# A change to a kernel

A Trainium2 kernel in raw Bass. Each change is traced through the code before it is run; then its result is given, and at the end why.

## The inputs

From the reference program:

~~~python
D_MODEL = 1024
BATCH = 1
SEQ = 512
DEPTH = 2
EPS = 1e-6
DA_HEADS = 8
DA_QK_DIM = 64
DA_V_DIM = 2 * DA_QK_DIM
DA_WIDTH = DA_HEADS * DA_V_DIM
Q_BLOCK = 128
ML_HEADS = 4
ML_QK_DIM = 128
ML_V_DIM = 256
ML_WIDTH = ML_HEADS * ML_V_DIM
ML_CHUNK = 128
CONV_WIDTH = 4
SG_GROUPS = 8
SG_CHUNK = 128
SG_WIDTH = 2 * D_MODEL
SG_GROUP_DIM = SG_WIDTH // SG_GROUPS
EVEN_SIZES = (
    DA_HEADS * 2 * DA_QK_DIM,
    DA_HEADS * 2 * DA_QK_DIM,
    DA_WIDTH,
    DA_WIDTH,
    2 * ML_HEADS * ML_QK_DIM,
    ML_WIDTH,
    ML_HEADS,
    ML_HEADS,
    ML_WIDTH,
    ML_WIDTH,
)
EVEN_IN = sum(EVEN_SIZES)
ODD_SIZES = (SG_WIDTH, SG_WIDTH, SG_WIDTH)
ODD_IN = sum(ODD_SIZES)
DEPTH_2 = 1
N_META = 16
CONV_WIDTH_2 = 3
D_CONV = D_MODEL
CONV_GROUPS = 16
SB_HEAD_DIM = 64
SB_HEADS = 16
D_ATTN = SB_HEADS * SB_HEAD_DIM
N_BRANCH = 2
D_IN = 3 * D_CONV + 3 * D_ATTN + N_BRANCH * D_MODEL
D_FF = 2816
RMS_EPS = 1e-6
_drawn_inputs = setup_inputs
def setup_inputs(seed=0):
    out = dict(first_inputs(seed))
    for name, value in second_inputs(seed + 1).items():
        if name != "x":
            out[name + "_2"] = value
    return out
def setup_inputs(seed=0):
    import zlib
    import numpy as np
    out = dict(_drawn_inputs(seed))
    spreads = {}
    factors = {'l0_b_igate': 64.0,
     'l0_conv_b': 3.16,
     'l0_lambda_q2': 5.565,
     'l0_lambda_k2': 27.493,
     'b_gate_2': 8.0,
     'l0_lambda_q1': 64.0,
     'l0_lambda_k1': 64.0}
    for name, (base, spread) in spreads.items():
        noise = np.random.default_rng([zlib.crc32(name.encode()), seed]).standard_normal(out[name].shape)
        drawn = base * np.exp(spread * noise) if base else spread * noise
        out[name] = __import__('jax').numpy.asarray(drawn.astype(out[name].dtype))
    for name, factor in factors.items():
        out[name] = (out[name] * factor).astype(out[name].dtype)
    return out
~~~

## The kernel

This version passes the check below. Parts that the changes do not touch are left out, as marked.

~~~python
import math
from contextlib import ExitStack
import concourse.bass as bass
from concourse import mybir
ALU = mybir.AluOpType
ACT = mybir.ActivationFunctionType
F32 = mybir.dt.float32
F32R = mybir.dt.float32r
BF16 = mybir.dt.bfloat16
AX_X = mybir.AxisListType.X
P = 128
EPS = 1e-6
# ... lines 13 to 18 stand in the diff
    return (const + NSLOT - 1) % NSLOT, const // NSLOT + (per // NSLOT) * it
def need(eng, sem, n):
    if not (isinstance(n, int) and n <= 0):
        eng.wait_ge(sem, n)
# ... lines 23 to 41 left out
):
    _, T, D = x.shape
    KD = D // P
    NT = T // P
    NM = meta_tokens_2.shape[0]
# ... lines 47 to 49 left out
    TA = TF - A0
    QD = l0_lambda_q1.shape[0]
    HD = D // (2 * QD)
    HM = l0_b_igate.shape[0]
    KW = l0_conv_w.shape[0]
# ... lines 55 to 60 left out
    G_0 = 0
    D_0 = G_0 + 1
    M_0 = D_0 + 4 * HD
# ... lines 64 to 87 left out
        for name, src in rows:
# ... lines 89 to 92 left out
    with ExitStack() as ctx:
# ... lines 94 to 102 left out
        def sb(reg, name, shape, dt=F32):
            n = 2 if dt == BF16 else 4
            for s in shape[1:]:
                n *= s
            t = nc.alloc_sbuf_tensor_at(name, shape, dt, offset=reg[1])
            reg[1] += (n + 31) // 32 * 32
            assert reg[1] <= reg[2] + 31, (name, reg)
            return t
        def again(reg, skip=0):
            return [reg[0], reg[0] + skip, reg[2]]
        const = region(4960 + 4 * P + 64 + 4 * NM)
        ident = sb(const, "ident", [P, P])
        ones = sb(const, "ones", [P, P])
# ... lines 116 to 121 left out
        half = sb(const, "half", [P, 8])
# ... lines 123 to 126 left out
        n_rs = sb(const, "n_rs", [P, 2 * NT])
# ... lines 128 to 137 left out
        ms = sb(const, "ms", [P, 8])
# ... lines 139 to 157 left out
        A = region(2 * KD * TA * 4)
        B = region(2 * KD * TA * 4)
        W = region(nc.sbuf_usable_end - place[0] - 64)
        gains, scaled, gained = {}, {}, {}
        def junction(q, reg):
            gains[q] = sb(reg, f"gains{q}", [P, 2, D])
            gained[q] = sb(reg, f"gained{q}", [P, D])
# ... lines 165 to 173 stand in the diff
        gmeta = sb(b_, "gmeta", [NM, D])
        xmeta = sb(b_, "xmeta", [NM, D])
        JUNCTION_BYTES = 5 * D * 4
        AT_W = (W[2] - W[0] - JUNCTION_BYTES) // 32 * 32
        junction(1, again(W, AT_W))
        gains[2], gained[2], scaled[2] = gains[1], gained[1], scaled[1]
        junction(3, again(B, KF * T * 4 - (A[2] - A[0])))
        gains[4], gained[4], scaled[4] = gains[3], gained[3], scaled[3]
        y_hi = sb(again(A), "y_hi", [P, 2 * KD, T], F32R)
        y_lo = sb(again(B), "y_lo", [P, 2 * KD, T], F32R)
        b_ = again(B, (2 * KD - 2) * T * 4)
        r_nm = sb(b_, "r_nm", [GROWS, T], F32R)
        r_iw = sb(b_, "r_iw", [GROWS, T], F32R)
        r_mt = sb(again(A, (2 * KD - 1) * T * 4), "r_mt", [GROWS, T], F32R)
        a_ = again(A, KD * T * 4)
        gate = sb(a_, "gate", [2 * HM, T])
        gi = sb(a_, "gi", [HM, T])
        gf = sb(a_, "gf", [HM, T])
# ... lines 192 to 197 stand in the diff
        ga = sb(b_, "ga", [HM, T])
        gm = sb(b_, "gm", [HM, T])
        gw = sb(b_, "gw", [HM, T])
        w_ = again(W)
# ... lines 202 to 224 left out
        m_cvin, m_to = turns(("m_cvin", [P, 2, T + 4]), ("m_to", [P, 2, T]))
        m_cvo, m_tr = turns(("m_cvo", [P, 2, T]), ("m_tr", [P, 2, T]))
# ... lines 227 to 230 left out
        m_vT, m_h = turns(("m_vT", [P, 2, T]), ("m_h", [P, 2, T]))
# ... lines 232 to 241 left out
        b_ = again(B)
# ... lines 243 to 307 left out
        pj = bank("pj", 2)
        zz = bank("zz", 2)
        tr = bank("tr", 2)
        tt, rb = tr[:, 0:1, :], tr[:, 1:2, :]
        oa = bank("oa", 2)
        oo, aux = oa[:, 0:1, :], oa[:, 1:2, :]
# ... lines 314 to 324 left out
        S = sems("setup", "rows_in first_in meta_in zeros consts ones turned copied lam_step meta_step")
        N = sems("norm", "done summed power1 gained residual squared power2 scaled turned rounded split eps")
        gains_in = [sem(f"gains_in{q}") for q in range(5)]
        G = sems("gates", "copied moved_f step")
        DA = sems("diff", "qk v vturned vtok tanh zs scores nmax exp probs turned probsT pv square o sums mean power "
                          "diag spread y yhi ylo")
        ML = sems("mlstm", "conv_in conv silu_t qk v vturned vtok kturned ktok rows spread dmask enm products weights "
                           "update state den num tanh_o h square sums mean power diag spread_r tanh_z zs y yhi "
                           "ylo")
        SV = sems("spatial", "loaded masked turned half gelu sums mean power")
        SU = sems("gating", "gelu tanh z scaled mixed y yhi ylo")
        MX = sems("mix", "half q k v b c x g conv vturned vtok z log w a turned probsT pv o ychi yclo pc "
# ... lines 337 to 345 left out
        FF = sems("ffn", "half u conv gelu y yhi ylo")
        out_stored = sem("out_stored")
        DIFF_COLS = (0, D, 2 * D, 3 * D)
        MQ, MK, MV, MG = 4 * D, 4 * D + HM * P, 5 * D, 6 * D
        MO = MG + 2 * HM
        MZ = MO + D
        MIX_COLS = (3 * D, 4 * D, 5 * D, 0, D, 2 * D, 6 * D, 7 * D)
        HALF = [slice(0, TA // 2), slice(TA // 2, TA)]
# ... lines 354 to 359 stand in the diff
            return slice(t * P, (t + 1) * P)
        def weight_tile(w, c, r0=0):
            return w[r0:r0 + KD * P, bass.ds(c, P)].rearrange("(k p) n -> p k n", p=P)
        def weight_rows(w, r, c0=0):
            return w[bass.ds(r, P), c0:c0 + D].rearrange("p (m n) -> p m n", n=P)
        def column(name, k=0):
            r, at = col[name]
            return cols[r][:, bass.ds(at + k, 1)]
        block = ctx.enter_context(nc.Block())
        @block.sync
        def _(sp):
            for t in range(NT):
                sp.dma_start(h[:, t, :], x[0, t * P:(t + 1) * P, :]).then_inc(x_in[t], 16)
            def fetch(n, it, per, src):
                slot, _ = weight_slot(n, it, per)
                sp.wait_ge(lo_done, n + per * it + 1)
                sp.dma_start(raw[:, slot], src).then_inc(raw_in[slot], 16)
# ... lines 377 to 419 left out
            for t in range(NT):
                sp.wait_ge(N["residual"], 3 * NT + t + 1)
# ... lines 422 to 424 left out
        def _(pool):
# ... lines 426 to 445 left out
            for r in (1, 2):
                for name, src in ROWS[r]:
                    a = col[name][1]
                    pool.dma_start(vrow[a:a + src.shape[0], r, :], src).then_inc(S["rows_in"], 16)
            pool.dma_start(mt[:, :], meta_tokens_2).then_inc(S["meta_in"], 16)
            pool.dma_start(gmeta[:, :], g_pre_mix_2[0].partition_broadcast(NM)).then_inc(S["meta_in"], 16)
            def power(mean, done, n):
                pool.wait_ge(mean, n)
                pool.tensor_tensor(rstd[:, 0:NT], ms[:, 0:NT], half[:, 0:NT], ALU.pow).then_inc(done, 1)
            eps = Chain(pool, N["eps"])
            def row_power(ready, n, dst, src, done):
# ... lines 457 to 459 left out
                pool.tensor_tensor(dst, src, half[0:rows, 0:width], ALU.pow).then_inc(done, 1)
# ... lines 461 to 465 left out
            pool.wait_ge(S["ones"], 1)
# ... lines 467 to 496 left out
        def _(act):
            link = Chain(act, act_chain)
            def split(n, it=0, per=0):
                slot, turn = weight_slot(n, it, per)
                act.wait_ge(raw_in[slot], 16 * turn + 16)
                act.wait_ge(tile_done, n + per * it + 1)
                act.activation(w_hi[:, slot], raw[:, slot], ACT.Copy).then_inc(hi_done, 1)
            def finished(n, it=0, per=0):
                act.wait_ge(tile_done, n + per * it + NSLOT + 1)
# ... lines 506 to 508 left out
            def sum_row(q, t):
                if t < NT - 1:
                    act.wait_ge(N["done"], (NT - 1) * (q - 1) + t + 1)
                else:
                    act.wait_ge(tile_done, {1: V_0, 2: P_0, 3: F_0, 4: N_0 + KF}[q] + NSLOT)
                if q == 4 and t >= 2:
                    act.wait_ge(N["summed"], NT * (q - 1) + t - 1)
                act.activation(scaled[q][:, t % 2, :], rows_of[q][t][:].rearrange("p b n -> p (b n)"), ACT.Square,
                               scale=D ** -0.5, accum_out=n_ms[:, t:t + 1]).then_inc(N["summed"], 1)
            def square_row(q, t):
# ... lines 519 to 526 stand in the diff
                for b in range(2):
                    act.activation(x_hi[:, b * (KD // 2):(b + 1) * (KD // 2), NM + t * P:NM + (t + 1) * P],
# ... lines 529 to 555 stand in the diff
            split(G_0 + AHEAD)
            finished(G_0)
            act.activation(gate[:], pj[0:2 * HM, 0, :], ACT.Copy).then_inc(G["copied"], 1)
            act.wait_ge(G["copied"], 1)
            act.dma_start(gf[:], gate[HM:2 * HM, :]).then_inc(G["moved_f"], 16)
            act.wait_ge(S["meta_step"], SETUP_META["turned"])
            act.activation(x_hi[:, :, 0:NM], rb[:, 0, 0:KD * NM].rearrange("p (k t) -> p k t", k=KD),
                           ACT.Copy).then_inc(S["meta_step"], 1)
# ... lines 564 to 578 left out
            def softmax(hd, qt):
                j, n = hd * NT + qt, (qt + 1) * P
                act.wait_ge(DA["nmax"], j + 1)
                need(act, DA["probs"], j)
# ... lines 583 to 588 stand in the diff
                        softmax(hd - 2, NT - 1)
                    if b > 0 and prev:
# ... lines 591 to 596 stand in the diff
                    if b == 3 and prev2:
# ... lines 598 to 603 stand in the diff
                        if prev2:
                            act.wait_ge(DA["scores"], (hd - 1) * NT)
                        finished(D_0 + b, hd, 4)
                        act.activation((qT, kT)[b][:, par, :], pj[:, bk, :], ACT.Copy).then_inc(DA["qk"], 1)
                    elif b == 2:
                        if prev:
                            act.wait_ge(DA["vturned"], hd)
                        finished(D_0 + b, hd, 4)
                        act.activation(vT[:], pj[:, bk, :], ACT.Copy).then_inc(DA["v"], 1)
                    else:
# ... lines 614 to 616 left out
                        act.activation(tz[:], pj[:, bk, :], ACT.Tanh, scale=0.5).then_inc(DA["tanh"], 1)
# ... lines 618 to 625 left out
            head(HD + 1, 1, proj=False, prev=False)
            def ml_tail(hd):
                for v in range(2):
                    act.wait_ge(ML["y"], hd * 2 + (v + 1))
                    act.activation(y_hi[:, bass.ds(hd * 2 + (KD + v), 1), :], m_y[:, v:v + 1, :],
                                   ACT.Copy).then_inc(ML["yhi"], 1)
            def ml_head(hd, tail=True):
                def begin(b):
# ... lines 634 to 659 stand in the diff
                    ins = act.activation(m_kd[:, 1, c, :], zz[:, 0, ch], ACT.Exp,
# ... lines 661 to 668 stand in the diff
                    act.activation(m_to[:, v, :], bk(4 + v), ACT.Tanh, scale=0.5).then_inc(ML["tanh_o"], 1)
                begin(6)
                finished(M_0 + 6, hd, 8)
                act.activation(m_tr[:, 0, :], bk(6), ACT.Tanh, scale=0.5).then_inc(ML["tanh_z"], 1)
                begin(7)
                for v in range(2):
                    act.wait_ge(ML["h"], hd * 2 + (v + 1))
                    act.activation(m_sq[:, v, :], m_h[:, v, :], ACT.Square).then_inc(ML["square"], 1)
# ... lines 677 to 682 stand in the diff
            split(O_0 + AHEAD)
            ml_tail(HM - 1)
# ... lines 685 to 690 left out
            act.wait_ge(ML["ylo"], 2 * HM)
# ... lines 692 to 709 left out
            def v_half(p):
                for t in range(NT):
                    if t < NT - 1:
                        act.wait_ge(SV["half"], (NT - 1) * p + t + 1)
# ... lines 714 to 727 left out
            def round_y(f):
                act.wait_ge(SU["y"], f + 1)
                act.activation(s_hi[:, bass.ds(f, 1), :], yb[:].unsqueeze(1), ACT.Copy).then_inc(SU["yhi"], 1)
            def uz(f, i, c, prev=True):
# ... lines 732 to 735 left out
                act.activation(ub[:], pj[:, (U_0 + c) % 2, :], ACT.Gelu_apprx_tanh).then_inc(SU["gelu"], 1)
                split(U_0 + c + 1 + AHEAD, i, 4)
                finished(U_0 + c + 1, i, 4)
                act.activation(zt[:], pj[:, (U_0 + c + 1) % 2, :], ACT.Tanh, scale=0.5).then_inc(SU["tanh"], 1)
# ... lines 740 to 782 left out
            def take(t, p, par, hf, first, src=None):
                src = pj[:, hf, :] if src is None else src
# ... lines 785 to 802 left out
                else:
                    g = t - 6
                    ins = act.activation(gates[:, g, bass.ds(p, 1), HALF[hf]], pj[:, hf:hf + 1, 0:HN], ACT.Tanh,
                                         scale=0.5, bias=hbg[:, bass.ds(p + g * KD, 1)])
# ... lines 807 to 869 left out
            for k in range(KD):
                act.wait_ge(MX["conv"], NP)
                act.activation(c_hi[:, k, :], yc[:, k, :], ACT.Copy).then_inc(MX["ychi"], 1)
# ... lines 873 to 875 left out
            for f in range(KD):
                split(A_0 + f + AHEAD)
                act.wait_ge(MX["pa"], 3 * f + 3)
                act.activation(m_hi[:, f, :], gates[:, 1, f, :], ACT.Copy).then_inc(MX["mhi"], 1)
# ... lines 880 to 897 left out
            def first_ups():
                for f in range(2):
                    if f == 1:
                        round_row(3, NT - 1)
                    act.wait_ge(FF["half"], f + 1)
                    act.activation(f_u[:, f, HALF[0]], FIRST_UP[f][0][:, 0:HN], ACT.Copy).then_inc(FF["u"], 1)
                for f in range(2):
                    finished(F_0 + 2 * f)
                    act.activation(f_u[:, f, HALF[1]], FIRST_UP[f][1][:, 0:HN], ACT.Copy).then_inc(FF["u"], 1)
# ... lines 907 to 911 left out
            def up(f, i, c):
# ... lines 913 to 915 left out
                for hf in range(2):
                    if hf == 0:
                        act.wait_ge(FF["half"], f + 1)
                    else:
                        finished(F_0 + c, i, 4)
                    act.activation(f_u[:, par, HALF[hf]], pj[:, hf, 0:HN], ACT.Copy).then_inc(FF["u"], 1)
# ... lines 922 to 928 left out
            def round_f(k, c):
# ... lines 930 to 932 left out
                act.activation(f_hi[:, c % NSLOT, :], yf[:, bass.ds(k, 1), :].rearrange("p a t -> p (a t)"),
                               ACT.Copy).then_inc(FF["yhi"], 1)
# ... lines 935 to 950 left out
        def _(pe):
            pe.sem_inc(tile_done, NSLOT)
            def product(n, it, per, dst, hi, lo, first=True, last=True, middle=None, ready=None):
                slot, _ = weight_slot(n, it, per)
                pe.wait_ge(lo_done, n + per * it + NSLOT + 1)
                for k in range(KD):
                    if k == KD // 2 and middle:
                        middle()
                    if ready:
                        ready(k)
                    pe.matmul(dst, w_hi[:, slot, k, :], hi(k), start=(first and k == 0), stop=False)
                    pe.matmul(dst, w_hi[:, slot, k, :], lo(k), start=False, stop=False)
                    ins = pe.matmul(dst, w_lo[:, slot, k, :], hi(k), start=False, stop=(last and k == KD - 1))
                ins.then_inc(tile_done, 1)
            def xh(k):
                return x_hi[:, k, NM:TF]
            def xl(k):
                return x_lo[:, k, NM:TF]
            def turn_row(q, t):
# ... lines 970 to 976 stand in the diff
                pe.matmul(rb[:, 0, :], ones_r[:], hi[:], start=True, stop=False)
                pe.wait_ge(diag, 2 * n)
                pe.matmul(rb[:, 0, :], ones_r[:], lo[:], start=False, stop=True).then_inc(done, 1)
            def abreast(ready, products):
                pe.wait_ge(lo_done, products[-1][0] + NSLOT + 1)
                for k in range(KD):
                    ready(k)
                    for n, dst, hi, lo, tok, done in products:
# ... lines 985 to 1028 left out
            def through(n, pairs, hi, lo, k, at):
                slot, _ = weight_slot(n, 0, 0)
                pe.wait_ge(lo_done, n + NSLOT + 1)
                for t in range(NT):
# ... lines 1033 to 1038 stand in the diff
                turn_row(0, t)
            pe.wait_ge(*x_ready(0, 1))
            halves0 = [slice(NM, NM + T // 2), slice(NM + T // 2, TF)]
# ... lines 1042 to 1051 left out
            ins.then_inc(S["turned"], 1)
# ... lines 1053 to 1056 left out
            pe.wait_ge(S["meta_step"], SETUP_META["scaled"])
# ... lines 1058 to 1061 left out
            pe.matmul(aux[:, 0, 8:10], ones[0:1, :], lamd[:], start=True, stop=True).then_inc(S["lam_step"], 1)
# ... lines 1063 to 1083 left out
            def turn_probs(hd, qt):
# ... lines 1085 to 1089 left out
                ins.then_inc(DA["turned"], 1)
# ... lines 1091 to 1101 left out
            def head(hd, par, proj=True, prev=True, prev2=True):
                for b in range(4):
                    n = D_0 + b
                    def middle():
                        if b != 3:
                            return
                        if prev2:
                            spread_rows(odg_hi, odg_lo, DA["diag"], hd - 1, DA["spread"])
                        if proj:
                            pe.wait_ge(DA["v"], hd + 1)
                            if prev:
                                pe.wait_ge(DA["vtok"], hd)
                            for t in range(NT):
                                ins = pe.transpose(aux[:, 0, t * P:(t + 1) * P], vT[:, t * P:(t + 1) * P], ident[:])
                            ins.then_inc(DA["vturned"], 1)
                    if proj and (b or prev):
                        if b == 0:
                            need(pe, DA["v"], hd)
                        elif b == 1:
                            if prev:
                                pe.wait_ge(DA["zs"], hd)
                            else:
                                pe.wait_ge(G["copied"], 1)
                        else:
# ... lines 1126 to 1135 stand in the diff
                        if prev:
                            pe.wait_ge(DA["vtok"], hd)
                        for t in range(NT):
                            ins = pe.matmul(aux[:, 0, t:t + 1], osq[:, t * P:(t + 1) * P], ones[:, 0:1],
# ... lines 1140 to 1163 left out
            def ml_head(hd, tail=True):
                def bk(b):
                    return pj[:, (M_0 + b) % 2, :]
                def proj(b, middle=None):
                    product(M_0 + b, hd, 8, bk(b), xh, xl, middle=middle)
                def v_turn(v, dst):
                    def turn():
                        pe.wait_ge(ML["v"], hd * 2 + (v + 1))
# ... lines 1172 to 1178 stand in the diff
                    pe.wait_ge(ML["zs"], hd * 2 - 1)
# ... lines 1180 to 1187 stand in the diff
                pe.matmul(zz[:, 0, :], m_sel[:], r_nm[:], start=True, stop=True)
                for c in range(NT):
# ... lines 1190 to 1197 stand in the diff
                ins.then_inc(ML["kturned"], 1)
                for c in range(NT):
# ... lines 1200 to 1215 stand in the diff
                    ins = pe.matmul(rb[:, 0, c * P:(c + 1) * P], m_nb[:, c - 1, :], m_qw[:, 0, c * P:(c + 1) * P],
                                    start=False, stop=(c == NT - 1), skip_group_check=True)
# ... lines 1218 to 1256 left out
            project(O_0, 2 * KD, 1, y_hi, y_lo, o_free,
                    lambda k: pe.wait_ge(DA["ylo"], HD) if k < KD else pe.wait_ge(ML["ylo"], k - KD + 1),
# ... lines 1259 to 1272 left out
            ins.then_inc(SV["turned"], 1)
            for b, dst in enumerate((oo, aux)):
                ins = pe.matmul(dst[:, 0, :], ones[0:1, :], brow[:, b * NT:(b + 1) * NT, :], start=True, stop=True)
            ins.then_inc(SV["turned"], 1)
            def uz(f, i, c, first=False):
# ... lines 1278 to 1285 left out
                pe.wait_ge(SU["scaled"], f + 1)
# ... lines 1287 to 1301 left out
            project(R_0, 2 * KD, 2, s_hi, s_lo, r_free, lambda k: pe.wait_ge(SU["ylo"], k + 1),
                    after=at_point({(2, 2): [lambda: turn_row(2, 0)], (3, 1): [lambda: turn_row(2, 1)]}))
            def halves(n, it, per, half_done, hi, lo, at, width, free, ready=None, middle=None):
# ... lines 1305 to 1313 left out
                for hf in range(2):
# ... lines 1315 to 1318 left out
                    dst = pj[:, hf, 0:width]
# ... lines 1320 to 1377 left out
                             slice(at + hf * width, at + (hf + 1) * width), tile_done if hf else MX["half"])
# ... lines 1379 to 1382 left out
            def pair(p, par, kind="in", prev=True, prev2=True, first=False):
                for t in range(8):
# ... lines 1385 to 1411 left out
                    elif kind == "in":
                        at, width = (0, FN) if t in (1, 2) else (A0, HN)
                        halves(P_0 + t, p, 8, MX["half"], x_hi, x_lo, at, width, free,
                               middle=turn_v if t == 3 else None)
# ... lines 1416 to 1492 left out
            def halo_whole():
                pe.wait_ge(N["gained"], 2 * NT + 1)
                halo(W_0 + NSLOT, zz)
            def halo_turn():
                pe.wait_ge(N["gained"], 2 * NT + 2)
# ... lines 1498 to 1529 left out
                             slice(A0 + hf * HN, A0 + (hf + 1) * HN), tile_done if hf else FF["half"])
# ... lines 1531 to 1549 left out
            project(N_0, KF, 4, f_hi, f_lo, n_free, lambda k: pe.wait_ge(FF["ylo"], k + 1), at=lambda k: k % NSLOT)
        @block.vector
        def _(dve):
# ... lines 1553 to 1556 left out
            dve.memset(half[:], -0.5).then_inc(S["ones"], 1)
            def split(n, it=0, per=0):
                slot, _ = weight_slot(n, it, per)
                dve.wait_ge(hi_done, n + per * it + 1)
                dve.tensor_tensor(w_lo[:, slot], raw[:, slot], w_hi[:, slot].bitcast(F32),
                                  ALU.subtract).then_inc(lo_done, 1)
            def gain_row(q, t):
                n = NT * (q - 1) + t
                dve.wait_ge(N["summed"], n + 1)
# ... lines 1566 to 1568 left out
                dve.tensor_tensor(gained[q][:], rows_of[q][t][:].rearrange("p b n -> p (b n)"), gains[q][:, 0, :],
                                  ALU.mult).then_inc(N["gained"], 1)
            def add_row(q, t):
                n = NT * (q - 1) + t
                dve.wait_ge(N["gained"], n + 1)
                dve.wait_ge(N["power1"], n + 1)
                dve.scalar_tensor_tensor(h[:, t, :], gained[q][:], n_rs[:, t:t + 1], h[:, t, :], ALU.mult,
                                         ALU.add).then_inc(N["residual"], 1)
            def scale_row(q, t):
# ... lines 1578 to 1584 stand in the diff
                    ks, tok = slice(b * (KD // 2), (b + 1) * (KD // 2)), slice(NM + t * P, NM + (t + 1) * P)
                    dve.wait_ge(N["rounded"], 2 * (NT * q + t) + b + 1)
                    dve.tensor_tensor(x_lo[:, ks, tok], rows_of[q][t][:, b, :].rearrange("p (k n) -> p k n", n=P),
                                      x_hi[:, ks, tok].bitcast(F32), ALU.subtract).then_inc(N["split"], 1)
            def diagonals(hi, lo, done):
                link(dve.tensor_copy(rs_hi[:], rstd[:, 0:NT]))
                link(dve.tensor_tensor(rs_lo[:], rstd[:, 0:NT], rs_hi[:].bitcast(F32), ALU.subtract))
                for dst, r in ((hi, rs_hi), (lo, rs_lo)):
                    dve.tensor_tensor(dst[:], ident[:].unsqueeze(1).to_broadcast([P, NT, P]),
                                      r[:].bitcast(F32).unsqueeze(2).to_broadcast([P, NT, P]),
                                      ALU.mult).then_inc(done, 1)
            scale_row(0, 0)
            scale_row(0, 1)
            rest_row(0, 0)
# ... lines 1599 to 1606 stand in the diff
            dve.wait_ge(S["meta_in"], 32)
            dve.wait_ge(S["meta_step"], SETUP_META["power"])
            dve.scalar_tensor_tensor(xmeta[:], mt[:], m_ms[:, 1:2], gmeta[:], ALU.mult,
                                     ALU.mult).then_inc(S["meta_step"], 1)
            dve.wait_ge(S["turned"], 1)
# ... lines 1612 to 1655 left out
            def gate_columns():
# ... lines 1657 to 1665 left out
                dve.wait_ge(G["step"], GATE_STEP["turned"])
# ... lines 1667 to 1685 left out
            def copy_turned(hd, qt):
                j = hd * NT + qt
                dve.wait_ge(DA["turned"], j + 1)
# ... lines 1689 to 1691 left out
            def head(hd, par, proj=True, prev=True, prev2=True):
                for b in range(4):
# ... lines 1694 to 1705 left out
                        combine(hd - 2, NT - 1)
                    if b > 0 and prev:
# ... lines 1708 to 1713 stand in the diff
                        dve.wait_ge(DA["square"], hd - 1)
                        dve.tensor_copy(o_sb[:], oo[:, 0, :]).then_inc(DA["o"], 1)
                        dve.wait_ge(DA["sums"], hd - 1)
                        dve.tensor_scalar(ms[:, 0:NT], aux[:, 0, 0:NT], 1.0 / P, EPS, ALU.mult,
                                          ALU.add).then_inc(DA["mean"], 1)
                    if b == 3 and prev2:
# ... lines 1720 to 1723 left out
                        dve.tensor_tensor(y_lo[:, bass.ds(hd - 2, 1), :], ysb[:].unsqueeze(1),
                                          y_hi[:, bass.ds(hd - 2, 1), :].bitcast(F32),
                                          ALU.subtract).then_inc(DA["ylo"], 1)
                    if b == 3 and proj:
# ... lines 1728 to 1730 left out
                        dve.tensor_copy(vtok[:, par].rearrange("p a b -> p (a b)"), aux[:, 0, :]).then_inc(DA["vtok"], 1)
# ... lines 1732 to 1746 left out
            def ml_tail(hd):
# ... lines 1748 to 1752 left out
                for v in range(2):
                    blk = bass.ds(hd * 2 + (KD + v), 1)
                    dve.wait_ge(ML["yhi"], hd * 2 + (v + 1))
                    dve.tensor_tensor(y_lo[:, blk, :], m_y[:, v:v + 1, :], y_hi[:, blk, :].bitcast(F32),
                                      ALU.subtract).then_inc(ML["ylo"], 1)
# ... lines 1758 to 1767 stand in the diff
                ins.then_inc(ML["conv"], 1)
            def silu(hd, c):
                dve.wait_ge(ML["silu_t"], hd * 2 + (c + 1))
                dve.scalar_tensor_tensor((m_qT, m_kT)[c][:], m_tcv[:, c, :], 1.0, m_cvo[:, c, :], ALU.add,
# ... lines 1772 to 1785 stand in the diff
                    ml_tail(hd - 1)
                begin(1)
                conv(hd, 1)
                silu(hd, 0)
                begin(2)
                silu(hd, 1)
                begin(3)
# ... lines 1793 to 1808 left out
                for v, src in enumerate((rb, aux)):
                    dve.wait_ge(ML["vturned"], hd * 2 + (v + 1))
                    dve.tensor_copy(m_v[:, :, v * P:(v + 1) * P],
                                    src[:, 0, :].rearrange("p (c n) -> p c n", c=NT)).then_inc(ML["vtok"], 1)
# ... lines 1813 to 1845 left out
            dve.wait_ge(DA["ylo"], HD)
# ... lines 1847 to 1901 left out
            dve.tensor_scalar(ms[:, 0:NT], vsum[:], 1.0 / (2 * D), EPS, ALU.mult, ALU.add).then_inc(SV["mean"], 1)
# ... lines 1903 to 1960 left out
            def finished(n, it=0, per=0):
                dve.wait_ge(tile_done, n + per * it + NSLOT + 1)
# ... lines 1963 to 2175 left out
            def ffn_conv(f, par):
                def taps(j):
                    return f_u[:, par, MA - (KW2 - 1) + j:MA - (KW2 - 1) + j + T], column("cw3", f + j * KF)
                src, w = taps(0)
                link(dve.tensor_scalar(f_c[:, par, :], src, w, None, ALU.mult))
                for j in range(1, KW2):
                    src, w = taps(j)
# ... lines 2183 to 2257 left out
~~~

## The check

Each version is built for the chip and then run in the instruction-level simulator with its race detector on. The run must end, and the outputs must be finite and agree with the reference within bounds. A version can fail by a data race, a semaphore race, a deadlock, NaN or inf, wrong values, a read of memory that it has not written, or a refusal by the build. The simulator fills memory that was never written with NaN and refuses most reads of bytes that still belong to an earlier tile.

## Change 1, to the kernel above

~~~diff
--- before.py
+++ after.py
@@ -13,6 +13,7 @@
 MASKED = -1e30
 LAM_INIT = 0.8 - 0.6 * math.exp(-0.3 * 0)
 NSLOT = 4
+WARM = 20
 AHEAD = 3
 def weight_slot(const, it, per):
     assert per % NSLOT == 0
@@ -165,9 +166,10 @@
             scaled[q] = sb(reg, f"scaled{q}", [P, 2, D])
         a_ = again(A)
         gains[0] = sb(a_, "gains0", [P, 1, D])
-        scaled[0] = sb(a_, "scaled0", [P, 2, D])
-        mt = sb(a_, "mt", [NM, D])
+        scaled[0] = sb(a_, "scaled0", [P, NT, D])
         b_ = again(B)
+        squares0 = sb(b_, "squares0", [P, D])
+        mt = sb(b_, "mt", [NM, D])
         vrow = sb(b_, "vrow", [P, 3, P])
         lamv = sb(b_, "lamv", [1, 4, QD])
         lamp = sb(b_, "lamp", [1, 2, QD])
@@ -192,6 +194,8 @@
         g_nm = sb(a_, "g_nm", [HM, T])
         g_iw = sb(a_, "g_iw", [HM, T])
         g_mt = sb(a_, "g_mt", [HM, T])
+        m_cvin0 = sb(again(A, (KD + 2) * T * 4), "m_cvin0", [P, 2, T + 4])
+        m_vT0 = sb(again(B, (KD + 2) * T * 4), "m_vT0", [P, 2, T])
         b_ = again(B, KD * T * 4)
         gt = sb(b_, "gt", [HM, T])
         gb = sb(b_, "gb", [HM, T])
@@ -354,6 +358,8 @@
         FULL = [slice(0, TF // 2), slice(TF // 2, TF)]
         HN, FN = TA // 2, TF // 2
         ROUND_O = ((), (), (), (), (), (0, 1), (2, 3), (4, 5, 6))
+        def row_buffer(q, t):
+            return scaled[q][:, t if q == 0 else t % 2, :]
         def x_ready(q, t):
             return N["split"], 2 * (NT * q + t) + 2
         def tokens(t):
@@ -519,8 +525,9 @@
                 if q:
                     act.wait_ge(N["residual"], NT * (q - 1) + t + 1)
                 else:
+                    need(act, N["squared"], t)
                     act.wait_ge(x_in[t], 16)
-                act.activation(scaled[q][:, t % 2, :], h[:, t, :], ACT.Square, scale=D ** -0.5,
+                act.activation(scaled[q][:, t % 2, :] if q else squares0[:], h[:, t, :], ACT.Square, scale=D ** -0.5,
                                accum_out=n_ms[:, NT + t:NT + t + 1]).then_inc(N["squared"], 1)
             def round_row(q, t):
                 act.wait_ge(N["turned"], NT * q + t + 1)
@@ -529,27 +536,26 @@
                                    rows_of[q][t][:, b, :].rearrange("p (k n) -> p k n", n=P),
                                    ACT.Copy).then_inc(N["rounded"], 1)
             act.dma_start(gains[0][:, 0, :], l0_pre_g.partition_broadcast(P)).then_inc(gains_in[0], 16)
+            act.wait_ge(S["ones"], 1)
+            act.activation(ms[:], half[:], ACT.Square)
+            for t in range(NT):
+                square_row(0, t)
             for name, src in ROWS[0]:
                 a = col[name][1]
                 act.dma_start(vrow[a:a + src.shape[0], 0, :], src).then_inc(S["first_in"], 16)
+            round_row(0, 0)
             for j, v in enumerate((l0_lambda_q1, l0_lambda_k1, l0_lambda_q2, l0_lambda_k2)):
                 act.dma_start(lamv[:, j, :], v.rearrange("(a d) -> a d", a=1)).then_inc(S["first_in"], 16)
+            round_row(0, 1)
+            split(G_0)
+            split(G_0 + 1)
+            round_row(0, 2)
             for j, v in enumerate((l0_b_igate, l0_b_fgate)):
                 act.dma_start(bif[:, j:j + 1], v.rearrange("(d a) -> d a", a=1)).then_inc(S["first_in"], 16)
-            square_row(0, 0)
-            square_row(0, 1)
-            round_row(0, 0)
-            square_row(0, 2)
-            round_row(0, 1)
-            split(G_0)
-            square_row(0, 3)
-            split(G_0 + 1)
-            round_row(0, 2)
             round_row(0, 3)
             split(G_0 + 2)
             act.wait_ge(S["meta_in"], 32)
-            act.wait_ge(N["turned"], 3)
-            act.activation(scaled[0][0:NM, 0, :], mt[:], ACT.Square, scale=D ** -0.5,
+            act.activation(squares0[0:NM, :], mt[:], ACT.Square, scale=D ** -0.5,
                            accum_out=m_ms[:, 0:1]).then_inc(S["meta_step"], 1)
             act.wait_ge(S["lam_step"], LAM_STEP["products"])
             act.activation(lame[:], aux[:, 0, 8:10], ACT.Exp).then_inc(S["lam_step"], 1)
@@ -583,6 +589,17 @@
                 for c in range(2):
                     act.activation(pr[:, c, 0:n], zz[:, c, 0:n], ACT.Exp, bias=nmx[:, c:c + 1], scale=QD ** -0.5,
                                    accum_out=lsum[:, c:c + 1]).then_inc(DA["exp"], 1)
+            def first_ml(b, prev):
+                if prev and b == 2:
+                    finished(M_0)
+                    act.activation(m_cvin0[:, 0, KW - 1:KW - 1 + T], pj[:, M_0 % 2, :], ACT.Copy).then_inc(ML["conv_in"], 1)
+                if prev and b == 3:
+                    finished(M_0 + 1)
+                    act.activation(m_cvin0[:, 1, KW - 1:KW - 1 + T], pj[:, (M_0 + 1) % 2, :],
+                                   ACT.Copy).then_inc(ML["conv_in"], 1)
+                if not prev and b == 1:
+                    finished(M_0 + 2)
+                    act.activation(m_vT0[:, 0, :], pj[:, M_0 % 2, :], ACT.Copy).then_inc(ML["v"], 1)
             def head(hd, par, proj=True, prev=True, prev2=True):
                 for b in range(4):
                     if b == 0 and prev2:
@@ -591,6 +608,8 @@
                         softmax(hd - 1, b - 1)
                     if proj:
                         split(D_0 + b + AHEAD, hd, 4)
+                    elif b % 2:
+                        split(M_0 + AHEAD + b // 2 + (0 if prev else 2))
                     if b == 2 and prev2:
                         act.wait_ge(DA["pv"], (hd - 1) * NT)
                         act.activation(osq[:], oo[:, 0, :], ACT.Square).then_inc(DA["square"], 1)
@@ -598,6 +617,7 @@
                         act.wait_ge(DA["y"], hd - 1)
                         act.activation(y_hi[:, bass.ds(hd - 2, 1), :], ysb[:].unsqueeze(1), ACT.Copy).then_inc(DA["yhi"], 1)
                     if not proj:
+                        first_ml(b, prev)
                         continue
                     bk = (D_0 + b) % 2
                     if b < 2:
@@ -634,26 +654,26 @@
                     split(M_0 + b + AHEAD, hd, 8)
                 def bk(b):
                     return pj[:, (M_0 + b) % 2, :]
-                begin(0)
                 if tail:
+                    begin(0)
                     act.wait_ge(ML["h"], hd * 2)
-                finished(M_0, hd, 8)
-                act.activation(m_cvin[:, 0, KW - 1:KW - 1 + T], bk(0), ACT.Copy).then_inc(ML["conv_in"], 1)
-                if tail:
+                    finished(M_0, hd, 8)
+                    act.activation(m_cvin[:, 0, KW - 1:KW - 1 + T], bk(0), ACT.Copy).then_inc(ML["conv_in"], 1)
                     ml_tail(hd - 1)
-                begin(1)
-                finished(M_0 + 1, hd, 8)
-                act.activation(m_cvin[:, 1, KW - 1:KW - 1 + T], bk(1), ACT.Copy).then_inc(ML["conv_in"], 1)
+                    begin(1)
+                    finished(M_0 + 1, hd, 8)
+                    act.activation(m_cvin[:, 1, KW - 1:KW - 1 + T], bk(1), ACT.Copy).then_inc(ML["conv_in"], 1)
                 act.wait_ge(ML["conv"], hd * 2 + 1)
                 act.activation(m_tcv[:, 0, :], m_cvo[:, 0, :], ACT.Tanh, scale=0.5).then_inc(ML["silu_t"], 1)
-                begin(2)
+                if tail:
+                    begin(2)
                 act.wait_ge(ML["conv"], hd * 2 + 2)
                 act.activation(m_tcv[:, 1, :], m_cvo[:, 1, :], ACT.Tanh, scale=0.5).then_inc(ML["silu_t"], 1)
                 if tail:
                     act.wait_ge(ML["ylo"], hd * 2)
-                finished(M_0 + 2, hd, 8)
-                act.activation(m_vT[:, 0, :], bk(2), ACT.Copy).then_inc(ML["v"], 1)
-                begin(3)
+                    finished(M_0 + 2, hd, 8)
+                    act.activation(m_vT[:, 0, :], bk(2), ACT.Copy).then_inc(ML["v"], 1)
+                    begin(3)
                 act.wait_ge(ML["spread"], hd * 3 + 3)
                 for c in range(NT):
                     ch = slice(c * P, (c + 1) * P)
@@ -661,8 +681,9 @@
                                          bias=acol[:, c, bass.ds(hd, 1)])
                 ins.then_inc(ML["dmask"], 1)
                 act.activation(m_enm[:], oo[:, 0, :], ACT.Exp, scale=-1.0).then_inc(ML["enm"], 1)
-                finished(M_0 + 3, hd, 8)
-                act.activation(m_vT[:, 1, :], bk(3), ACT.Copy).then_inc(ML["v"], 1)
+                if tail:
+                    finished(M_0 + 3, hd, 8)
+                    act.activation(m_vT[:, 1, :], bk(3), ACT.Copy).then_inc(ML["v"], 1)
                 for v in range(2):
                     begin(4 + v)
                     finished(M_0 + 4 + v, hd, 8)
@@ -677,6 +698,8 @@
                 act.wait_ge(ML["zs"], hd * 2 + 1)
                 finished(M_0 + 7, hd, 8)
                 act.activation(m_tr[:, 0, :], bk(7), ACT.Tanh, scale=0.5).then_inc(ML["tanh_z"], 1)
+            finished(M_0 + 3)
+            act.activation(m_vT0[:, 1, :], pj[:, (M_0 + 3) % 2, :], ACT.Copy).then_inc(ML["v"], 1)
             ml_head(0, tail=False)
             with act.Fori(1, HM) as i:
                 ml_head(i)
@@ -970,7 +993,7 @@
                 pe.wait_ge(N["scaled"], NT * q + t + 1)
                 for k in range(KD):
                     ins = pe.transpose(rows_of[q][t][:, k // NT, (k % NT) * P:(k % NT + 1) * P],
-                                       scaled[q][:, t % 2, k * P:(k + 1) * P], ident[:])
+                                       row_buffer(q, t)[:, k * P:(k + 1) * P], ident[:])
                 ins.then_inc(N["turned"], 1)
             def spread_rows(hi, lo, diag, n, done):
                 pe.wait_ge(diag, 2 * n - 1)
@@ -1033,6 +1056,8 @@
                     ins = rows_product(pairs[t], slot, hi, lo, k, slice(at + t * P, at + (t + 1) * P), False, False)
                 ins.then_inc(tile_done, 1)
             pe.wait_ge(S["consts"], 1)
+            for k in range(WARM):
+                pe.transpose(pj[:, 0, 0:P], ident[:], ident[:])
             for t in range(NT):
                 if t == NT - 1:
                     pe.wait_ge(*x_ready(0, 0))
@@ -1126,10 +1151,14 @@
                             pe.wait_ge(DA["qk"], hd * 2 + (b - 1))
                         product(n, hd, 4, pj[:, n % 2, :], xh, xl, middle=middle)
                     elif not proj:
-                        middle()
-                        if b == (0 if prev else 2):
+                        if prev and b in (0, 2):
                             pe.wait_ge(DA["v"] if b == 0 else DA["zs"], HD)
                             product(M_0 + b // 2, 0, 8, pj[:, (M_0 + b // 2) % 2, :], xh, xl)
+                        elif not prev and b in (0, 3):
+                            pe.wait_ge(ML["conv_in"], 1 if b == 0 else 2)
+                            n = M_0 + (2 if b == 0 else 3)
+                            product(n, 0, 8, pj[:, n % 2, :], xh, xl)
+                        middle()
                     if b == 2 and prev2:
                         pe.wait_ge(DA["square"], hd - 1)
                         pe.wait_ge(G["step"], GATE_STEP["columns"])
@@ -1172,7 +1201,8 @@
                         if v:
                             pe.wait_ge(ML["ktok"], hd + 1)
                         for t in range(NT):
-                            ins = pe.transpose(dst[:, 0, t * P:(t + 1) * P], m_vT[:, v, t * P:(t + 1) * P], ident[:])
+                            ins = pe.transpose(dst[:, 0, t * P:(t + 1) * P],
+                                               (m_vT if tail else m_vT0)[:, v, t * P:(t + 1) * P], ident[:])
                         ins.then_inc(ML["vturned"], 1)
                     return turn
                 if tail:
@@ -1180,8 +1210,9 @@
                     proj(0, lambda: ml_spread(hd - 1))
                     pe.wait_ge(ML["zs"], hd * 2)
                     proj(1)
-                pe.wait_ge(ML["conv_in"], hd * 2 + 1)
-                proj(2)
+                if tail:
+                    pe.wait_ge(ML["conv_in"], hd * 2 + 1)
+                    proj(2)
                 pe.wait_ge(ML["rows"], hd + 1)
                 pe.matmul(tt[:, 0, :], m_sel[:], r_iw[:], start=True, stop=True).then_inc(ML["spread"], 1)
                 pe.matmul(oo[:, 0, :], m_sel[:], r_mt[:], start=True, stop=True).then_inc(ML["spread"], 1)
@@ -1190,8 +1221,14 @@
                     ins = pe.matmul(zz[:, 0, c * P:(c + 1) * P], ident_b[:], mask_ge[:], start=False, stop=(c == NT - 1),
                                     skip_group_check=True)
                 ins.then_inc(ML["spread"], 1)
-                pe.wait_ge(ML["conv_in"], hd * 2 + 2)
-                proj(3, v_turn(0, rb))
+                if tail:
+                    pe.wait_ge(ML["conv_in"], hd * 2 + 2)
+                    proj(3, v_turn(0, rb))
+                else:
+                    pe.wait_ge(DA["ylo"], HD)
+                    v_turn(0, rb)()
+                    pe.wait_ge(ML["v"], 1)
+                    proj(4)
                 pe.wait_ge(ML["qk"], hd * 2 + 2)
                 for t in range(NT):
                     ins = pe.transpose(aux[:, 0, t * P:(t + 1) * P], m_kT[:, t * P:(t + 1) * P], ident[:])
@@ -1200,16 +1237,21 @@
                     ch = slice(c * P, (c + 1) * P)
                     ins = pe.matmul(zz[:, 1, ch], m_kT[:, ch], m_qT[:, ch], start=True, stop=True)
                 ins.then_inc(ML["products"], 1)
-                pe.wait_ge(ML["v"], hd * 2 + 1)
-                proj(4, v_turn(1, aux))
+                if tail:
+                    pe.wait_ge(ML["v"], hd * 2 + 1)
+                    proj(4, v_turn(1, aux))
+                else:
+                    pe.wait_ge(ML["v"], 2)
+                    proj(5, v_turn(1, aux))
                 pe.wait_ge(ML["vtok"], hd * 2 + 2)
                 pe.wait_ge(ML["weights"], hd * 2 + 2)
                 pe.wait_ge(ML["enm"], hd + 1)
                 for c, dst in enumerate((zz, tt, oo)):
                     pe.matmul(dst[:, 0, 0:VW], m_kd[:, 0, c, :], m_v[:, c, :], start=True,
                               stop=True).then_inc(ML["update"], 1)
-                pe.wait_ge(ML["v"], hd * 2 + 2)
-                proj(5)
+                if tail:
+                    pe.wait_ge(ML["v"], hd * 2 + 2)
+                    proj(5)
                 pe.wait_ge(ML["state"], hd + 1)
                 pe.matmul(rb[:, 0, :], ones[:], m_qw[:, 1, :], start=True, stop=True)
                 for c in range(1, NT):
@@ -1578,7 +1620,7 @@
                 dve.wait_ge(N["power2"], NT * q + t + 1)
                 if q == 0 and t == 0:
                     dve.wait_ge(gains_in[0], 16)
-                dve.scalar_tensor_tensor(scaled[q][:, t % 2, :], h[:, t, :], n_rs[:, NT + t:NT + t + 1],
+                dve.scalar_tensor_tensor(row_buffer(q, t), h[:, t, :], n_rs[:, NT + t:NT + t + 1],
                                          gains[q][:, 1 if q else 0, :], ALU.mult, ALU.mult).then_inc(N["scaled"], 1)
             def rest_row(q, t):
                 for b in range(2):
@@ -1599,8 +1641,8 @@
             scale_row(0, 2)
             rest_row(0, 1)
             split(G_0)
+            split(G_0 + 1)
             scale_row(0, 3)
-            split(G_0 + 1)
             rest_row(0, 2)
             rest_row(0, 3)
             split(G_0 + 2)
@@ -1708,6 +1750,8 @@
                         combine(hd - 1, b - 1)
                     if proj:
                         split(D_0 + b + AHEAD, hd, 4)
+                    elif b % 2:
+                        split(M_0 + AHEAD + b // 2 + (0 if prev else 2))
                     if proj and not prev:
                         gate_steps(b)
                     if b == 2 and prev2:
@@ -1758,10 +1802,11 @@
             def conv(hd, c):
                 blk = hd + c * HM
                 dve.wait_ge(ML["conv_in"], hd * 2 + (c + 1))
-                link(dve.tensor_scalar(m_cvo[:, c, :], m_cvin[:, c, KW - 1:KW - 1 + T], column("cw0", blk + (KW - 1) * KD),
+                src = m_cvin0 if isinstance(hd, int) else m_cvin
+                link(dve.tensor_scalar(m_cvo[:, c, :], src[:, c, KW - 1:KW - 1 + T], column("cw0", blk + (KW - 1) * KD),
                                        column("cb0", blk), ALU.mult, ALU.add))
                 for j in range(KW - 1):
-                    ins = dve.scalar_tensor_tensor(m_cvo[:, c, :], m_cvin[:, c, j:j + T], column("cw0", blk + j * KD),
+                    ins = dve.scalar_tensor_tensor(m_cvo[:, c, :], src[:, c, j:j + T], column("cw0", blk + j * KD),
                                                    m_cvo[:, c, :], ALU.mult, ALU.add)
                     if j < KW - 2:
                         link(ins)
@@ -1772,14 +1817,15 @@
                                          ALU.mult).then_inc(ML["qk"], 1)
             def ml_head(hd, tail=True):
                 def begin(b):
-                    split(M_0 + b + AHEAD, hd, 8)
+                    if tail or b > AHEAD:
+                        split(M_0 + b + AHEAD, hd, 8)
                 begin(0)
                 dve.tensor_tensor(m_sel[:], ident[0:GROWS, bass.ds(hd, 1)].to_broadcast([GROWS, P]),
                                   ident[0:GROWS, bass.ds(hd + 32, 1)].to_broadcast([GROWS, P]),
                                   ALU.add).then_inc(ML["rows"], 1)
                 if tail:
                     ml_diagonals(hd - 1)
-                dve.memset(m_cvin[:, :, 0:KW - 1], 0.0)
+                dve.memset((m_cvin if tail else m_cvin0)[:, :, 0:KW - 1], 0.0)
                 dve.memset(m_v[:, :, 2 * P:VW], 1.0)
                 conv(hd, 0)
                 if tail:
~~~

### Trace

1. Hunks, in order.
   - `WARM = 20` is added.
   - `scaled0` grows to NT rows in A. `squares0` is new at B+0, and `mt` moves to B.
   - `m_cvin0` is at A+(KD+2)*T*4 and `m_vT0` at B+(KD+2)*T*4.
   - `row_buffer` indexes by t when q==0.
   - `square_row` writes `squares0` with a `need` on N["squared"].
   - Setup on ACT: `ms` from `half`, squares first, DMAs later. The meta square loses its `turned` wait.
   - `first_ml` and the `elif b % 2` splits are added on ACT and DVE.
   - ACT `ml_head(0)` skips b 0 to 3.
   - PE: warm transposes into pj bank 0. M_0+1 moves from head HD+1 to head HD, M_0+2 and M_0+3 move into head HD+1, and projections 4 and 5 shift earlier.
   - DVE: `scale_row(0,3)` moves after `split(G_0 + 1)`, `conv` picks its source, and `begin` is conditional.

2. Setup buffers. With D=1024, A holds gains0 at 0..4096 and scaled0 at 4096..20480. B holds squares0 to 4096, mt to 8192, vrow to 9728, lamv to 10752, lamp to 11264, gmeta to 15360 and xmeta to 19456. Each region is 2*KD*TA*4, over 32 KiB, so both fit.

3. New aliases. `gate` (A+16384) and `gi` (18432) lie on row 3 of scaled0. ACT writes `gate` after `finished(G_0)`, and PE issues that product after transposing row 3; matmuls complete in program order. `gi` derives from the gates and comes later still. `xmeta` (15360..19456) now overlaps `gt` (16384) and `gb` (18432). PE reads xmeta before its lambda matmul into `aux[:, 0, 8:10]`, and ACT's `lame` waits for that matmul. The DVE lines between there and `gate_steps` are left out. The printed order puts the meta and lambda setup first, so no printed line shows a race.

4. Squares on ACT: t=0 has no wait on squared, t=1 waits squared>=1, and t=3 waits >=3. Is the meta square's write to `squares0` ordered after row 3's? `round_row(0, 3)` waits turned>=4, which needs scaled 4, power2 4 and squared 4. That chain replaces the removed wait.

5. Does the setup order hang? DVE goes scale 0, 1, rest 0, scale 2, rest 1, split 0, split 1, scale 3. ACT goes round 0, round 1, split 0, split 1, then round 2, which needs turned 3 and so only scale 2. `round_row(0, 3)` needs scale 3, which DVE reaches once hi_done is 2. PE's fourth row needs split>=2, from rest 0. The delayed `first_in` DMAs hang on turned 1 to 3 at most; the printed PE code turns those rows first. No cycle shows.

6. `act.activation(ms[:], half[:], ACT.Square)` has no increment. It follows S["ones"]>=1, raised by the memset of `half`. Both are [P, 8]. The next printed writer of `ms` is DVE after DA["square"], a later ACT increment. The Trainium skill's PSUM page says the ScalarE queue is strict FIFO and that engine-attached updates fire on completion. The warm transposes read `ident` after S["consts"] and write pj, whose later writers are on PE too.

7. Weight slots. HD=8, D_0=1, M_0=33. `split(n)` waits tile_done>=n+1, which means product n-4 is done.
   - Head 7 splits 32 to 35.
   - Head 8: b=1 splits 36 (product 32 done), b=3 splits 37 (product 33, PE head 8 b=0).
   - Head 9: b=1 splits 38 (product 34, PE head 8 b=2), b=3 splits 39 (product 35, PE head 9 b=0).
   - `begin(4)` splits 40 (product 36, PE head 9 b=3).

   DVE mirrors it: `b > AHEAD` first holds at 4. No number is skipped or doubled, and per*it is 0 in both forms.

8. pj banks. 33 is bank 1, 34 bank 0, 35 bank 1, 36 bank 0, 37 bank 1, 38 bank 0. Product 34 waits zs>=8, the release of product 32. Product 35 waits conv_in>=1 (33 read) and 36 waits conv_in>=2 (34 read). Product 37 waits v>=1 (35 read, from `pj[:, M_0 % 2, :]`, bank 1, correct). Product 38 waits v>=2 (36 read). Every reuse has its wait.

9. Could head 9 lock? PE's b=0 needs conv_in 1, made in ACT head 8 b=2 after `finished(M_0)`. PE's b=3 needs conv_in 2 from ACT head 8 b=3, whose product is PE head 8 b=2. ACT head 9 b=3 splits 39 before waiting for DA["y"], and of ACT's work DVE waits there only on that split before it raises DA["y"]. The chain runs forward.

10. `m_cvin0` spans A 20480..24608: gf, g_nm and 32 bytes of g_iw. `m_vT0` spans B 20480..24576: ga and gm. The gate rows are worked in head 0 and after; PE waits GATE_STEP["columns"] in head 2, while the new writes start in head 8. The r_nm, r_iw and r_mt copies are in left-out lines, so their order is not printed. y_hi and y_lo blocks 10 and up are first written by `ml_tail(1)`, in `ml_head(2)`, after head 0's conv and transposes. r_nm (B 28672) and r_mt (A 30720) lie clear.

11. `m_cvin0` contents: ACT writes columns 3..514, DVE's memset writes 0..2, and conv reads j..j+511 with j up to 3. All of them are written under that name, and `isinstance(hd, int)` selects it only for hd 0. PE uses `m_vT0` when tail is false, and ACT fills both halves.

12. Waits lost in `ml_head(0)`. conv_in>=1 used to follow all of ACT's head work, which protected DVE's `m_cvo` write and PE's tt, oo and zz. DVE reaches `ml_head(0)` only after the last ylo, which waited for ACT's yhi 8 and the spread from PE. PE waits ML["rows"]>=1, raised after that point. For rb, `pe.wait_ge(DA["ylo"], HD)` is explicit and 8 is reached in head 9. The earlier ordering is recovered.

13. Projection 5 ahead of the updates: `v_turn(1, aux)` waits ktok>=1 and v>=2, neither of which needs the update. Loop totals after head 0 are conv_in 2 and v 2, so `hd * 2 + 1` still fits for hd=1.

14. Weighing: no printed line yields a fault. The riskiest access is PE's early writes after the dropped conv_in waits, closed by ML["rows"] and DA["ylo"]. What remains is the new xmeta/gt overlap and the gate rows under `m_cvin0`, whose order rests partly on left-out lines. The forecast is a pass.

Verdict before the run: it passes the check (chance of passing: 82 in 100).

### Result

The version passed the check. It also gave the right result on a Trainium2 chip.

## Why change 1 passed

A near version deadlocked:

~~~text
DeadlockException: Deadlock detected!
simulate(): machine quiescent with 14 timeline(s) still parked — deadlock:
  Core 0: DVE waits for ACT, ACT waits for DVE.
  The program has branches, so an instruction said to be still to come may never run.
  Core 0: DVE is stuck at I-11069 (TensorTensor, kernel.py:1603): hi_done (Sem108) is 37 and must be >= 38. ACT I-1452 (Activation, kernel.py:509) would add 1, but comes 2 instructions after I-1449, where ACT is stuck; 129 more instructions would add to it.
  Core 0: ACT is stuck at I-1449 (Activa
~~~

From that version to this one:

~~~diff
--- before.py
+++ after.py
@@ -591,6 +591,4 @@
                                    accum_out=lsum[:, c:c + 1]).then_inc(DA["exp"], 1)
             def first_ml(b, prev):
-                if b % 2:
-                    split(M_0 + AHEAD + b // 2 + (0 if prev else 2))
                 if prev and b == 2:
                     finished(M_0)
@@ -611,4 +609,6 @@
                     if proj:
                         split(D_0 + b + AHEAD, hd, 4)
+                    elif b % 2:
+                        split(M_0 + AHEAD + b // 2 + (0 if prev else 2))
                     if b == 2 and prev2:
                         act.wait_ge(DA["pv"], (hd - 1) * NT)
~~~

The fragile place is the order of weight splits in the diff heads without projections. At `b == 3` with `prev2`, ACT waits `DA["y"]` at `hd - 1` before the `y_hi` copy. DVE, in the same block, first does `split(M_0 + AHEAD + b // 2 + (0 if prev else 2))`, whose wait is `hi_done >= n + 1`. This version keeps ACT's matching `elif b % 2:` split ahead of the `DA["y"]` wait, so ACT supplies `hi_done` before it asks DVE for `DA["y"]`.

The near version split inside `first_ml`, called only at `if not proj:`, after that wait. With M_0 = 33, head 8 at b = 3 splits tile 33 + 3 + 1 = 37, which needs `hi_done` 38. The message shows DVE held at 37 of 38 and the ACT split I-1452 two instructions behind the stuck I-1449. That instruction is likely the `y_hi` copy, as the message is cut off and DVE's increment of `DA["y"]` is in left-out lines. At b = 1 no such wait stood in between, so tile 36 had passed.

The deciding rule comes from the code and the message: two in-order queues must not each put the wait on the other before the increment the other needs. The chip result for this version is reported as right.

The trace in hindsight. The forecast was right. Step 9 decided it, "splits 39 before waiting for DA["y"]", with the tile counts of step 7. It tested that order in head 9 only; the near version stopped in head 8 on tile 37, where the same printed order holds. Step 14 named another access as riskiest. Steps 3, 4 and 10 rested partly on left-out lines: the reads of `xmeta`, the Pool wait behind `power2`, and the copies of the gate rows. The pass settles their doubts for the simulated run: no race was reported on `xmeta` over `gt` or `gb`, or on `m_cvin0` and `m_vT0` over the gate rows.

To carry over. When weight splits move into a phase with fewer of its own steps, compare for each block the order of split and cross-engine waits on both ACT and DVE. The engine that raises `hi_done` must do so before it waits for work that the other engine does after its own split.
